# A change to a kernel

A Trainium2 kernel in Tile for eight cores. Each change is traced through the code before it is run; then its result is given, and at the end why.

## The inputs

From the reference program:

~~~python
D_MODEL = 1024
BATCH = 1
SEQ = 256
DEPTH = 1
ATTN_HEADS = 8
ATTN_WIDTH = D_MODEL // 2
ATTN_HEAD_DIM = ATTN_WIDTH // ATTN_HEADS
MLSTM_HEADS = 4
MLSTM_WIDTH = D_MODEL - ATTN_WIDTH
MLSTM_HEAD_DIM = MLSTM_WIDTH // MLSTM_HEADS
IN_COLS = 3 * ATTN_WIDTH + 2 * MLSTM_WIDTH
CONV_WIDTH = 4
MLSTM_CHUNK = 64
MOBA_BLOCK = 256
MOBA_TOPK = 3
MOBA_QCHUNK = 32
D_FF = ((8 * D_MODEL // 3 + 127) // 128) * 128
N_MOD = 9
EPS = 1e-6
kernel_name = 'hymba_moba_mlstm_macaron_adaln'
_first_inputs = setup_float32
_narrow_inputs = setup_float32
~~~

The reference program's inputs, by name, type and shape, before any split over the cores:

~~~text
x: bfloat16 [1, 256, 1024]
c: bfloat16 [1, 1024]
w_ada: bfloat16 [1, 1024, 9216]
b_ada: bfloat16 [1, 9216]
ffn1_norm: bfloat16 [1, 1024]
ffn1_w_gate: bfloat16 [1, 1024, 2816]
ffn1_w_up: bfloat16 [1, 1024, 2816]
ffn1_w_down: bfloat16 [1, 2816, 1024]
mix_norm: bfloat16 [1, 1024]
w_in: bfloat16 [1, 1024, 2560]
conv_w: bfloat16 [1, 4, 512]
conv_b: bfloat16 [1, 512]
w_q_m: bfloat16 [1, 4, 128, 128]
w_k_m: bfloat16 [1, 4, 128, 128]
w_v_m: bfloat16 [1, 4, 128, 128]
w_if: bfloat16 [1, 1536, 8]
b_if: bfloat16 [1, 8]
mlstm_norm: bfloat16 [1, 512]
mlstm_skip: bfloat16 [1, 512]
attn_norm: bfloat16 [1, 512]
w_out: bfloat16 [1, 1024, 1024]
ffn2_norm: bfloat16 [1, 1024]
ffn2_w_gate: bfloat16 [1, 1024, 2816]
ffn2_w_up: bfloat16 [1, 1024, 2816]
ffn2_w_down: bfloat16 [1, 2816, 1024]
final_norm: bfloat16 [1024]
~~~

## The kernel

This version passes the check below. Parts that the changes do not touch are left out, as marked.

~~~python
from concourse import bass, mybir
BF = mybir.dt.bfloat16
FH = mybir.dt.float16
F32 = mybir.dt.float32
I32 = mybir.dt.int32
AF = mybir.ActivationFunctionType
ALU = mybir.AluOpType
AX = mybir.AxisListType
ET = mybir.EngineType
ALL = ("core_a", "core_b", "hbm")
HEAD = ("core_a", "core_b")
EPS = 1e-6
def input_shard_spec():
    return {
        "c": (None, ALL),
        "w_ada": (None, ALL, None),
        "ffn1_w_gate": (None, None, ALL),
        "ffn1_w_up": (None, None, ALL),
        "ffn1_w_down": (None, ALL, None),
        "ffn2_w_gate": (None, None, ALL),
        "ffn2_w_up": (None, None, ALL),
        "ffn2_w_down": (None, ALL, None),
# ... lines 23 to 27 left out
        "w_if": (None, HEAD, None),
# ... lines 29 to 31 left out
def kernel(tc, ins, outs):
    nc = tc.nc
    G = [list(range(8))]
    V, S, PE, GP, SP = nc.vector, nc.scalar, nc.tensor, nc.gpsimd, nc.sync
    def after(dma, ev):
        tc.add_manual_dep(dma.ins, ev.ins.name, mybir.DependencyInfo(mybir.DependencyClass.Sync, mybir.DependencyReason.DATA), reason="load order")
# ... lines 38 to 40 left out
    ):
        def ps(name):
            return pa.tile([128, 512], F32, name=name, tag="a")
        def pst(name, dt=BF):
            return pa.tile([128, 1024], dt, name=name, tag="a")
        def T(name, shape, dt=F32):
            return sb.tile(list(shape), dt, name=name)
        ag1 = T("ag1", [128, 8, 16])
        ag2 = T("ag2", [128, 8, 8])
        ag3 = T("ag3", [128, 8, 16])
        ag4 = T("ag4", [128, 8, 32])
        r1 = [T(f"r1{h}", [128, 8, 128], BF) for h in "ab"]
        h2a = [T(f"h2{h}", [128, 8, 128], FH) for h in "ab"]
        gr = T("gr", [128, 8, 4])
        mixar = T("mixar", [64, 8, 32], BF)
        mixmr = T("mixmr", [128, 8, 32], BF)
        h3a = [T(f"h3{h}", [128, 8, 128], BF) for h in "ab"]
        r2 = [T(f"r2{h}", [128, 8, 128], BF) for h in "ab"]
        yall = [T(f"yall{h}", [32, 8, 512], BF) for h in "ab"]
        shared = [ag1, ag2, ag3, ag4, *r1, *h2a, gr, mixar, mixmr, *h3a, *r2, *yall]
        x_sb = T("x_sb", [128, 2, 1024], BF)
        ct = T("ct", [128, 1], BF)
        ada = T("ada", [128, 9216], BF)
        rows = T("rows", [104, 128], BF)
        wg1, wu1, wg2, wu2 = (T(n, [128, 8, 352], BF) for n in ("wg1", "wu1", "wg2", "wu2"))
        wd1, wd2 = (T(n, [128, 3, 1024], BF) for n in ("wd1", "wd2"))
        win = T("win", [128, 8, 448], BF)
        woa = T("woa", [64, 8, 1024], BF)
        wom = T("wom", [128, 4, 1024], BF)
        xown = T("xown", [32, 1024], BF)
        wqkv = T("wqkv", [128, 3, 128], BF)
        rows2 = T("rows2", [7, 128], BF)
        an_r = T("an_r", [8, 64], BF)
        wif = T("wif", [128, 3, 8], BF)
        bif = T("bif", [1, 8], BF)
        with (
            tc.collective(replica_groups=G, shared_outs=[t[:] for t in shared], sems=len(shared)) as cc,
            tc.manual_schedule(engines={ET.PE, ET.Activation, ET.DVE, ET.Pool, ET.SP}),
        ):
            sems = dict(zip([id(t) for t in shared], cc.sems))
            def exchange(dst, src, repeat=None, rearrange=None):
                kw = dict(repeat=repeat) if repeat else dict(rearrange=rearrange)
                s = sems[id(dst)]
                n = cc.remote_dma_broadcast_einops(dst[:], src, remote_sem=s, **kw)
                cc.wait_inc(s, n, acquire=[dst[:]])
            def allgather(dst, src):
                exchange(dst, src, repeat="R p f -> S p R f")
            def alltoall(dst, src):
                exchange(dst, src, rearrange="R p S f -> S p R f")
            x2d = ins["x"][0]
            wa = ins["w_ada"][0]
            def ld(dst, src, ev=None, eng=SP):
                d = eng.dma_start(out=dst, in_=src)
                if ev is not None:
                    after(d, ev)
                return d
            def kp(src):
                return src.rearrange("(k p) f -> p k f", p=128)
            def ld_ada(c0, c1, ev=None):
                ld(ada[:, c0 * 128:c1 * 128], wa[:, c0 * 128:c1 * 128], ev)
# ... lines 101 to 134 stand in the diff
                p = ps("warm")
# ... lines 136 to 148 stand in the diff
            def ada_piece(c0, c1, dst, nm, copy):
                p = ps(nm + "p")
                n = c1 - c0
                for j in range(n):
                    PE.matmul(p[:, j:j + 1], lhsT=ada[:, (c0 + j) * 128:(c0 + j + 1) * 128], rhs=ct[:], start=True, stop=True)
                snd = T(nm + "s", [128, n])
                e = copy(snd[:], p[:, 0:n])
                allgather(dst, snd[:])
                return e
            def ada_sum(c0, c1, src, nm):
                t = T(nm + "t", [128, c1 - c0])
                V.tensor_reduce(t[:], src[:].rearrange("p r c -> p c r"), axis=AX.X, op=ALU.add)
                V.tensor_tensor(mods[:, c0:c1], t[:], cons[:, c0:c1], ALU.add)
            def norm_scale(nm, sc_col, norm_col):
                t = T(nm, [128, 8])
                V.scalar_tensor_tensor(t[:], in0=mods[:, sc_col:sc_col + 8], scalar=1.0, in1=cons[:, norm_col:norm_col + 8], op0=ALU.add, op1=ALU.mult)
# ... lines 165 to 228 stand in the diff
                pd = {}
                def down(d, i):
                    f0, fs = FT[i]
                    if d not in pd:
                        pd[d] = ps(nm + "pd")
                    PE.matmul(pd[d][:, 0:256], lhsT=wd[0:fs, i, d * 128:(d + 1) * 128], rhs=act[0:fs, i, :], start=i == 0, stop=i == 2)
                for d in range(3):
                    down(d, 0)
                    down(d, 1)
                for d in range(3):
                    down(d, 2)
                ev = []
                for d in range(8):
                    if d >= 3:
                        for i in range(3):
                            down(d, i)
                    o = part[d // 4][:, :, (d % 4) * 32:(d % 4) * 32 + 32]
                    pv = pd[d][:, 0:256].rearrange("p (s t) -> p s t", s=8)
                    if d % 2:
                        e = V.tensor_scalar(o, pv, hg[:, d:d + 1], None, op0=ALU.mult)
                    else:
                        e = S.activation(o, pv, AF.Copy, scale=hg[:, d:d + 1])
# ... lines 251 to 256 stand in the diff
                for r in range(8):
                    PE.matmul(p[:, 0:128], lhsT=ident[:], rhs=recv[h][:, r, :], start=r == 0, stop=r == 7)
                return p
            def b3(ap):
                return ap.unsqueeze(2).to_broadcast([128, 4, 32])
            def r3(t):
                return t[:].unsqueeze(1).to_broadcast([128, 4, 32])
            def k3(ap):
                return ap.rearrange("p (k t) -> p k t", k=4)
            class Norm:
                def __init__(self, nm, A):
                    self.nm, self.A = nm, A
                    self.sq = T(nm + "sq", [128, 256], BF)
                    self.u = [T(f"{nm}u{h}", [128, 128]) for h in "ab"]
                    self.p = ps(nm + "ss")
                def half(self, x, h):
                    sl = slice(h * 128, h * 128 + 128)
                    S.activation(self.sq[:, sl], x[:, sl], AF.Square)
                    V.tensor_tensor(k3(self.u[h][:]), k3(x[:, sl]), b3(self.A[:, h * 4:h * 4 + 4]), ALU.mult)
                    for k in range(4 * h, 4 * h + 4):
                        PE.matmul(self.p[:, 0:32], lhsT=onesb[:], rhs=self.sq[:, k * 32:(k + 1) * 32], start=k == 0, stop=k == 7)
                def finish(self):
# ... lines 279 to 286 stand in the diff
                return e
            x0T = T("x0T", [128, 256])
            vec = T("vec", [128, 7])
            diag = T("diag", [128, 4, 128], BF)
            wT = T("wT", [128, 3, 128], BF)
            wif16 = T("wif16", [128, 3, 16], BF)
# ... lines 293 to 340 stand in the diff
            warm(16)
            def h2(k):
                return h2a[k // 4][:, :, (k % 4) * 32:(k % 4) * 32 + 32]
            def proj(p, c0, n):
                for k in range(8):
                    PE.matmul(p[0:n, 0:256], lhsT=win[:, k, c0:c0 + n], rhs=h2(k), start=k == 0, stop=k == 7)
# ... lines 347 to 366 stand in the diff
                PE.matmul(o, lhsT=xm[:, 4 + t * 128:132 + t * 128], rhs=wgate[:, 16:32], start=True, stop=False)
                PE.matmul(o, lhsT=onesb[0:1, :], rhs=b16[:], start=False, stop=False)
                PE.matmul(o, lhsT=xc[:, t * 128:(t + 1) * 128], rhs=wgate[:, 0:16], start=False, stop=True)
            gs = T("gs", [128, 8, 4])
            ev4 = V.tensor_copy(gs[:].rearrange("p s (t g) -> p t s g", t=2), p_g[:, 0:32].rearrange("p (t s g) -> p t s g", t=2, s=8))
# ... lines 372 to 390 stand in the diff
            for t in range(2):
                n = 128 * (t + 1)
                V.tensor_reduce(mx[:, t:t + 1], p_s[t][:, 0:n], axis=AX.X, op=ALU.max)
            V.tensor_scalar(mx[:], mx[:], -0.125, None, op0=ALU.mult)
# ... lines 395 to 525 stand in the diff
            V.tensor_scalar(g2p[:], mods[:, 40:48], 1.0, None, op0=ALU.add)
            for d in range(8):
                for r in range(4):
                    PE.matmul(p_w[d // 4][:, (d % 4) * 32:(d % 4) * 32 + 32], lhsT=wom[:, r, d * 128:(d + 1) * 128], rhs=mixmr[:, 2 * r, :], start=False, stop=d % 4 == 3 and r == 3, skip_group_check=True)
            x2 = T("x2", [128, 256])
            n3 = Norm("n3", A3)
            for h in range(2):
                sl = slice(h * 128, h * 128 + 128)
# ... lines 534 to 559 stand in the diff
~~~

## The check

Each version is built for the chip and then run in the instruction-level simulator with its race detector on. The run must end, and the outputs must be finite and agree with the reference within bounds. A version can fail by a data race, a semaphore race, a deadlock, NaN or inf, wrong values, a read of memory that it has not written, or a refusal by the build. The simulator fills memory that was never written with NaN and refuses most reads of bytes that still belong to an earlier tile. Tile gives a tile its slot at its first write; tiles of one tag take their slots in the order in which the code first writes them, while other ready work may be reordered; a deadlock over slots is found when the kernel is built.

## Change 1, to the kernel above

~~~diff
--- before.py
+++ after.py
@@ -101,34 +101,48 @@
             def ld_down(dst, src, ev=None):
                 ld(dst[:, 0:2, :], kp(src[0][0:256, :]), ev)
                 ld(dst[0:96, 2, :], src[0][256:352, :], ev)
+            S.preload_act_table_set("natural_log_exp_and_others")
+            ld_ada(0, 16)
+            ld(ct[:], ins["c"][0].rearrange("(p o) -> p o", o=1))
+            ld(rows[0:72, :], ins["b_ada"][0].rearrange("(r f) -> r f", f=128))
             ld(x_sb[:, 0, :], x2d[0:128, :])
             ld(x_sb[:, 1, :], x2d[128:256, :])
-            ld_ada(0, 16)
-            ld(ct[:], ins["c"][0].rearrange("(p o) -> p o", o=1), eng=S)
-            ld(rows[0:72, :], ins["b_ada"][0].rearrange("(r f) -> r f", f=128), eng=S)
             for i, n in enumerate(("ffn1_norm", "mix_norm", "ffn2_norm")):
-                ld(rows[72 + 8 * i:80 + 8 * i, :], ins[n][0].rearrange("(r f) -> r f", f=128), eng=S)
-            ld(rows[96:104, :], ins["final_norm"].rearrange("(r f) -> r f", f=128), eng=S)
-            ld(wg1[:], kp(ins["ffn1_w_gate"][0]))
-            S.preload_act_table_set("silu_and_others")
+                ld(rows[72 + 8 * i:80 + 8 * i, :], ins[n][0].rearrange("(r f) -> r f", f=128))
+            ld(rows[96:104, :], ins["final_norm"].rearrange("(r f) -> r f", f=128))
             ident = T("ident", [128, 128], BF)
             identh = T("identh", [128, 128], FH)
             identf = T("identf", [128, 128])
             onesb = T("onesb", [128, 128], BF)
-            onesf = T("onesf", [128, 128])
-            trif = T("trif", [128, 128])
+            onesf = T("onesf", [128, 256])
+            tri = T("tri", [128, 256])
+            ntri = T("ntri", [128, 256])
+            nones = T("nones", [1, 128])
             mask = T("mask", [128, 256], BF)
+            maskT = T("maskT", [128, 384], BF)
             xm = T("xm", [128, 260], FH)
+            vm = T("vm", [128, 2, 129], BF)
+            zrow = T("zrow", [1, 256])
+            epst = T("epst", [128, 1])
             dummy = T("dummy", [128, 256], BF)
+            V.memset(dummy[:], 0.0)
             GP.memset(ident[:], 0.0)
             GP.affine_select(ident[:], ident[:], pattern=[[1, 128]], compare_op=ALU.not_equal, fill=1.0, base=0, channel_multiplier=-1)
-            V.memset(dummy[:], 0.0)
+            V.memset(epst[:], EPS)
             V.memset(onesb[:], 1.0)
             V.memset(onesf[:], 1.0)
             V.memset(mask[:], 0.0)
+            V.memset(maskT[:], 0.0)
             V.memset(xm[:, 0:4], 0.0)
-            GP.affine_select(trif[:], onesf[:], pattern=[[1, 128]], compare_op=ALU.is_ge, fill=0.0, base=0, channel_multiplier=-1)
+            V.memset(vm[:, :, 128:129], 1.0)
+            V.memset(zrow[:], 0.0)
+            V.memset(nones[:], -1.0)
+            V.memset(ntri[:], -1.0)
+            GP.affine_select(tri[:], onesf[:], pattern=[[1, 256]], compare_op=ALU.is_ge, fill=0.0, base=0, channel_multiplier=-1)
+            GP.affine_select(ntri[:], ntri[:], pattern=[[1, 256]], compare_op=ALU.is_ge, fill=0.0, base=0, channel_multiplier=-1)
             GP.affine_select(mask[:, 128:256], mask[:, 128:256], pattern=[[-1, 128]], compare_op=ALU.is_ge, fill=-1e30, base=0, channel_multiplier=1)
+            GP.affine_select(maskT[:, 0:128], maskT[:, 0:128], pattern=[[1, 128]], compare_op=ALU.is_ge, fill=-1e30, base=0, channel_multiplier=-1)
+            GP.affine_select(maskT[:, 256:384], maskT[:, 256:384], pattern=[[1, 128]], compare_op=ALU.is_ge, fill=-1e30, base=0, channel_multiplier=-1)
             V.tensor_copy(identh[:], ident[:])
             V.tensor_copy(identf[:], ident[:])
             def warm(n):
@@ -136,13 +150,9 @@
                 for _ in range(n):
                     PE.matmul(p[:, 0:256], lhsT=dummy[:, 0:128], rhs=dummy[:], start=True, stop=True)
             def rsqrt(nm, src, scale, shape):
-                x, y, t = T(nm + "x", shape), T(nm + "y", shape), T(nm + "t", shape)
-                V.tensor_scalar(x[:], src, scale, EPS, op0=ALU.mult, op1=ALU.add)
-                V.tensor_scalar(y[:].bitcast(I32), x[:].bitcast(I32), -0.5, 1597463007.0, op0=ALU.mult, op1=ALU.add)
-                for _ in range(2):
-                    V.tensor_tensor(t[:], y[:], y[:], ALU.mult)
-                    V.scalar_tensor_tensor(t[:], in0=t[:], scalar=-0.5, in1=x[:], op0=ALU.mult, op1=ALU.mult)
-                    V.scalar_tensor_tensor(y[:], in0=t[:], scalar=1.5, in1=y[:], op0=ALU.add, op1=ALU.mult)
+                x, y = T(nm + "x", shape), T(nm + "y", shape)
+                S.activation(x[:], src, AF.Ln, scale=scale, bias=epst[0:shape[0], :])
+                S.activation(y[:], x[:], AF.Exp, scale=-0.5)
                 return y
             mods = T("mods", [128, 72])
             cons = T("cons", [128, 104])
@@ -165,64 +175,72 @@
                 return t
             ss = T("ss", [128, 2])
             junk = T("junk", [128, 2, 1024], BF)
-            S.activation(junk[:, 0, :], x_sb[:, 0, :], AF.Square, accum_out=ss[:, 0:1])
-            V.scalar_tensor_tensor(junk[:, 1, :], in0=x_sb[:, 1, :], scalar=1.0, in1=x_sb[:, 1, :], op0=ALU.mult, op1=ALU.mult, accum_out=ss[:, 1:2])
+            warm(10)
+            ev1 = ada_piece(0, 16, ag1, "ad1", V.tensor_copy)
+            V.scalar_tensor_tensor(junk[:, 0, :], in0=x_sb[:, 0, :], scalar=1.0, in1=x_sb[:, 0, :], op0=ALU.mult, op1=ALU.mult, accum_out=ss[:, 0:1])
+            S.activation(junk[:, 1, :], x_sb[:, 1, :], AF.Square, accum_out=ss[:, 1:2])
             rst = rsqrt("n1", ss[:], 1.0 / 1024, [128, 2])
-            warm(8)
-            ev1 = ada_piece(0, 16, ag1, "ad1", S.copy)
+            S.preload_act_table_set("silu_and_others")
+            ld(wg1[:, 0:4], kp(ins["ffn1_w_gate"][0])[:, 0:4], ev1)
+            ld(wg1[:, 4:8], kp(ins["ffn1_w_gate"][0])[:, 4:8], ev1)
+            ld(wu1[:], kp(ins["ffn1_w_up"][0]), ev1)
+            ld_ada(16, 24, ev1)
+            ld_down(wd1, ins["ffn1_w_down"], ev1)
+            warm(4)
             tpc = pst("consT")
             PE.transpose(tpc[:, 0:104], rows[:], ident[0:104, 0:104])
-            S.copy(cons[:], tpc[:, 0:104])
-            ld_ada(16, 24, ev1)
-            ld(wu1[:], kp(ins["ffn1_w_up"][0]), ev1)
-            ld_ada(24, 40, ev1)
-            ld_down(wd1, ins["ffn1_w_down"], ev1)
-            xn = T("xn", [128, 2, 1024], FH)
-            xT = [pst("xTa", FH), pst("xTb", FH)]
-            for t in range(2):
-                V.tensor_scalar(xn[:, t, :], x_sb[:, t, :], rst[:, t:t + 1], None, op0=ALU.mult)
-                for k in range(8):
-                    c0 = (k % 4) * 256 + t * 128
-                    PE.transpose(xT[k // 4][:, c0:c0 + 128], xn[:, t, k * 128:(k + 1) * 128], identh[:])
-            warm(14)
+            V.tensor_copy(cons[:], tpc[:, 0:104])
+            warm(6)
+            dg1 = T("dg1", [128, 2, 128], FH)
+            xT = [ps(f"xT{i}") for i in range(4)]
+            for t in range(2):
+                V.tensor_scalar(dg1[:, t, :], identh[:], rst[:, t:t + 1], None, op0=ALU.mult)
+            for k in range(8):
+                for t in range(2):
+                    c0 = (k % 2) * 256 + t * 128
+                    PE.matmul(xT[k // 2][:, c0:c0 + 128], lhsT=x_sb[:, t, k * 128:(k + 1) * 128], rhs=dg1[:, t, :], start=True, stop=True)
+            warm(4)
             pid = SP.partition_id()
             ld(xown[:], x2d[bass.ds(pid * 32, 32), :])
             wi = kp(ins["w_in"][0])
             for j, n in enumerate(("w_q_m", "w_k_m", "w_v_m")):
                 ld(wqkv[:, j, :], ins[n][0, 0])
+            ld(wif[:], ins["w_if"][0].rearrange("(w p) g -> p w g", p=128))
+            ld(bif[:], ins["b_if"][0:1, :])
             ld(rows2[0:4, :], ins["conv_w"][0])
             ld(rows2[4:5, :], ins["conv_b"][0:1, :])
             ld(rows2[5:6, :], ins["mlstm_skip"][0:1, :])
             ld(rows2[6:7, :], ins["mlstm_norm"][0:1, :])
             ld(an_r[:], ins["attn_norm"][0].rearrange("(r f) -> r f", f=64))
-            ld(wif[:], ins["w_if"][0].rearrange("(w p) g -> p w g", p=128))
-            ld(bif[:], ins["b_if"][0:1, :])
+            ld_ada(24, 40)
             ld(win[:, :, 0:128], wi[:, :, bass.ds(1536 + (pid // 2) * 128, 128)])
             ada_sum(0, 16, ag1, "ad1")
             A1 = norm_scale("A1", 8, 72)
             h1 = T("h1", [128, 8, 256], FH)
-            for k in range(8):
-                src = xT[k // 4][:, (k % 4) * 256:(k % 4) * 256 + 256]
-                if k % 2:
+            KORD = (0, 2, 1, 3, 4, 6, 5, 7)
+            for k in KORD:
+                src = xT[k // 2][:, (k % 2) * 256:(k % 2) * 256 + 256]
+                if k in (2, 3, 6, 7):
                     S.activation(h1[:, k, :], src, AF.Identity, scale=A1[:, k:k + 1], bias=mods[:, k:k + 1])
                 else:
                     V.tensor_scalar(h1[:, k, :], src, A1[:, k:k + 1], mods[:, k:k + 1], op0=ALU.mult, op1=ALU.add)
             FT = ((0, 128), (128, 128), (256, 96))
-            IDN = lambda ap: ap
-            def ffn(nm, rhs, wg, wu, wd, gcol, recv, mid=None, mid2=None):
+            def ffn(nm, rhs, kord, wg, wu, wd, gcol, recv, mid=None, mid2=None):
                 act = T(nm + "act", [128, 3, 256], BF)
                 sg = T(nm + "sg", [128, 3, 256])
+                pg = [ps(nm + "pg") for _ in FT]
                 for i, (f0, fs) in enumerate(FT):
-                    pg, pu = ps(nm + "pg"), ps(nm + "pu")
-                    for p, w in ((pg, wg), (pu, wu)):
-                        for k in range(8):
-                            PE.matmul(p[0:fs, 0:256], lhsT=w[:, k, f0:f0 + fs], rhs=rhs(k), start=k == 0, stop=k == 7)
-                    S.activation(sg[0:fs, i, :], pg[0:fs, 0:256], AF.Silu)
+                    for n, k in enumerate(kord):
+                        PE.matmul(pg[i][0:fs, 0:256], lhsT=wg[:, k, f0:f0 + fs], rhs=rhs(k), start=n == 0, stop=n == 7)
+                    S.activation(sg[0:fs, i, :], pg[i][0:fs, 0:256], AF.Silu)
+                S.preload_act_table_set("natural_log_exp_and_others")
+                for i, (f0, fs) in enumerate(FT):
+                    pu = ps(nm + "pu")
+                    for n, k in enumerate(kord):
+                        PE.matmul(pu[0:fs, 0:256], lhsT=wu[:, k, f0:f0 + fs], rhs=rhs(k), start=n == 0, stop=n == 7)
                     V.tensor_tensor(act[0:fs, i, :], sg[0:fs, i, :], pu[0:fs, 0:256], ALU.mult)
                     if i == 0 and mid:
                         mid()
-                if mid2:
-                    mid2()
                 hg = T(nm + "hg", [128, 8])
                 V.tensor_scalar(hg[:], mods[:, gcol:gcol + 8], 1.0, 0.5, op0=ALU.add, op1=ALU.mult)
                 part = [T(f"{nm}part{h}", [128, 8, 128], BF) for h in "ab"]
@@ -251,6 +269,8 @@
                     if d % 4 == 3:
                         alltoall(recv[d // 4], part[d // 4][:])
                         ev.append(e)
+                    if d == 3 and mid2:
+                        mid2()
                 return ev
             def recv_sum(nm, recv, h):
                 p = ps(nm + "pr")
@@ -279,8 +299,10 @@
                     self.r = rsqrt(self.nm, self.p[:, 0:32], 1.0 / 1024, [128, 32])
             def norm_send(n, shcol, dst, dt):
                 n.finish()
+                S.preload_act_table_set("silu_and_others")
                 for h in range(2):
                     V.tensor_tensor(k3(n.u[h][:]), k3(n.u[h][:]), r3(n.r), ALU.mult)
+                for h in range(2):
                     o = T(f"{n.nm}h{h}", [128, 128], dt)
                     e = V.tensor_tensor(k3(o[:]), k3(n.u[h][:]), b3(mods[:, shcol + h * 4:shcol + h * 4 + 4]), ALU.add)
                     allgather(dst[h], o[:])
@@ -293,48 +315,52 @@
             b16 = T("b16", [1, 16], BF)
             wgate = T("wgate", [128, 32], BF)
             anT = T("anT", [64, 8])
-            def f1_mid():
-                ada_piece(16, 24, ag2, "ad2", S.copy)
-            def f1_mid2():
-                ada_sum(16, 24, ag2, "ad2")
-                ada_piece(24, 40, ag3, "ad3", S.copy)
-            ev2 = ffn("f1", lambda k: h1[:, k, :], wg1, wu1, wd1, 16, r1, f1_mid, f1_mid2)
-            for c0, n, off in ((128, 64, pid * 64), (192, 64, 1024 + pid * 64), (256, 64, 512 + pid * 64), (320, 128, 2048 + (pid // 2) * 128)):
-                ld(win[:, :, c0:c0 + n], wi[:, :, bass.ds(off, n)], ev2[1])
-            tp = pst("prep")
-            for k in range(8):
-                PE.transpose(tp[:, k * 32:(k + 1) * 32], xown[:, k * 128:(k + 1) * 128], ident[0:32, 0:32])
-            for j in range(3):
-                PE.transpose(tp[:, 256 + j * 128:384 + j * 128], wqkv[:, j, :], ident[:])
-            PE.transpose(tp[:, 640:647], rows2[:], ident[0:7, 0:7])
-            PE.transpose(tp[0:64, 648:656], an_r[:], ident[0:8, 0:8])
-            V.tensor_copy(x0T[:], tp[:, 0:256])
-            S.copy(wT[:].rearrange("p a b -> p (a b)"), tp[:, 256:640])
-            V.tensor_copy(vec[:], tp[:, 640:647])
-            V.tensor_copy(anT[:], tp[0:64, 648:656])
             w16 = wif16[:].rearrange("p w (h d g) -> p w h d g", h=4, d=2)
             wv8 = wif[:].rearrange("p w (g h) -> p w h g", g=2)
             bi16 = b16[:].rearrange("p (h d g) -> p h d g", h=4, d=2)
             bi8 = bif[:].rearrange("p (g h) -> p h g", g=2)
-            for d in range(2):
-                for w in range(3):
-                    V.tensor_copy(w16[:, w, :, d, :], wv8[:, w])
-                V.tensor_scalar(bi16[:, :, d, :], bi8, 0.25, None, op0=ALU.mult)
-            ada_sum(24, 40, ag3, "ad3")
-            A2 = norm_scale("A2", 32, 80)
+            def f1_mid():
+                ada_piece(16, 24, ag2, "ad2", S.copy)
+                for d in range(2):
+                    for w in range(3):
+                        V.tensor_copy(w16[:, w, :, d, :], wv8[:, w])
+                    V.tensor_scalar(bi16[:, :, d, :], bi8, 0.25, None, op0=ALU.mult)
+            def f1_mid2():
+                ada_piece(24, 40, ag3, "ad3", S.copy)
+            ev2 = ffn("f1", lambda k: h1[:, k, :], KORD, wg1, wu1, wd1, 16, r1, f1_mid, f1_mid2)
+            def ld_win(c0, n, off, ev):
+                ld(win[:, :, c0:c0 + n], wi[:, :, bass.ds(off, n)], ev)
+            ld_win(320, 128, 2048 + (pid // 2) * 128, ev2[1])
+            ld_win(128, 64, pid * 64, ev2[1])
+            tp = pst("prep")
+            for j in range(3):
+                PE.transpose(tp[:, 256 + j * 128:384 + j * 128], wqkv[:, j, :], ident[:])
+            for k in range(8):
+                PE.transpose(tp[:, k * 32:(k + 1) * 32], xown[:, k * 128:(k + 1) * 128], ident[0:32, 0:32])
+            PE.transpose(tp[:, 640:647], rows2[:], ident[0:7, 0:7])
+            PE.transpose(tp[0:64, 648:656], an_r[:], ident[0:8, 0:8])
+            S.copy(wT[:].rearrange("p a b -> p (a b)"), tp[:, 256:640])
+            V.tensor_copy(x0T[:], tp[:, 0:256])
+            V.tensor_copy(vec[:], tp[:, 640:647])
+            V.tensor_copy(anT[:], tp[0:64, 648:656])
+            x1 = T("x1", [128, 256])
+            A2 = T("A2", [128, 8])
+            n2 = Norm("n2", A2)
+            for h in range(2):
+                p = recv_sum("f1", r1, h)
+                V.tensor_tensor(x1[:, h * 128:h * 128 + 128], p[:, 0:128], x0T[:, h * 128:h * 128 + 128], ALU.add)
+                if h == 0:
+                    ada_sum(24, 40, ag3, "ad3")
+                    V.scalar_tensor_tensor(A2[:], in0=mods[:, 32:40], scalar=1.0, in1=cons[:, 80:88], op0=ALU.add, op1=ALU.mult)
+                n2.half(x1, h)
+            ev3 = norm_send(n2, 24, h2a, FH)
+            ld_win(192, 64, 1024 + pid * 64, ev3)
+            ld_win(256, 64, 512 + pid * 64, ev3)
+            ld_ada(40, 72, ev3)
             pw = ps("pwc")
             PE.matmul(pw[:, 0:16], lhsT=wT[:, 0, :], rhs=wif16[:, 0, :], start=True, stop=False)
             PE.matmul(pw[:, 0:16], lhsT=wT[:, 1, :], rhs=wif16[:, 1, :], start=False, stop=True)
             PE.matmul(pw[:, 16:32], lhsT=wT[:, 2, :], rhs=wif16[:, 2, :], start=True, stop=True)
-            warm(6)
-            x1 = T("x1", [128, 256])
-            n2 = Norm("n2", A2)
-            for h in range(2):
-                p = recv_sum("f1", r1, h)
-                V.tensor_tensor(x1[:, h * 128:h * 128 + 128], p[:, 0:128], x0T[:, h * 128:h * 128 + 128], ALU.add)
-                n2.half(x1, h)
-            ev3 = norm_send(n2, 24, h2a, FH)
-            ld_ada(40, 72, ev3)
             S.copy(wgate[:], pw[:, 0:32])
             for j in range(4):
                 V.tensor_scalar(diag[:, j, :], ident[:], vec[:, j:j + 1], None, op0=ALU.mult)
@@ -347,20 +373,20 @@
             p_x = ps("p_x")
             proj(p_x, 0, 128)
             V.tensor_copy(xm[:, 4:260], p_x[:, 0:256])
-            p_qv = ps("p_qv")
-            proj(p_qv, 128, 128)
-            qv = T("qv", [128, 256], BF)
-            S.copy(qv[:], p_qv[:, 0:256])
+            p_z = ps("p_z")
+            proj(p_z, 320, 128)
+            zs = T("zs", [128, 256])
+            S.activation(zs[:], p_z[:, 0:256], AF.Silu)
             p_c = ps("p_c")
             for j in range(4):
                 PE.matmul(p_c[:, 0:256], lhsT=diag[:, j, :], rhs=xm[:, 1 + j:257 + j], start=j == 0, stop=j == 3)
             xc = T("xc", [128, 256], BF)
             S.activation(xc[:], p_c[:, 0:256], AF.Silu, bias=vec[:, 4:5])
             S.preload_act_table_set("natural_log_exp_and_others")
-            p_k = ps("p_k")
-            proj(p_k, 256, 64)
-            kT = T("kT", [64, 256], BF)
-            V.tensor_copy(kT[:], p_k[0:64, 0:256])
+            p_qv = ps("p_qv")
+            proj(p_qv, 128, 128)
+            qv = T("qv", [128, 256], BF)
+            V.tensor_copy(qv[:], p_qv[:, 0:256])
             p_g = ps("p_g")
             for t in range(2):
                 o = p_g[:, t * 16:(t + 1) * 16]
@@ -372,19 +398,58 @@
             alltoall(gr, gs[:])
             ld(woa[:], ins["w_out"][0][0:512, :].rearrange("(r p) f -> p r f", p=64), ev4)
             ld(wom[:], kp(ins["w_out"][0][512:1024, :]), ev4)
-            ev_wo = ld(wg2[:], kp(ins["ffn2_w_gate"][0]), ev4)
             p_m = ps("p_m")
             PE.matmul(p_m[:, 0:256], lhsT=wqkv[:, 0, :], rhs=xc[:], start=True, stop=True)
             PE.matmul(p_m[:, 256:512], lhsT=wqkv[:, 1, :], rhs=xc[:], start=True, stop=True)
+            qm = T("qm", [128, 256], BF)
+            km = T("km", [128, 256], BF)
+            S.activation(km[:], p_m[:, 256:512], AF.Copy, scale=128.0 ** -0.5)
+            S.copy(qm[:], p_m[:, 0:256])
+            p_k = ps("p_k")
+            proj(p_k, 256, 64)
+            kT = T("kT", [64, 256], BF)
+            V.tensor_copy(kT[:], p_k[0:64, 0:256])
+            p_vm = ps("p_vm")
+            for t in range(2):
+                PE.matmul(p_vm[:, t * 128:(t + 1) * 128], lhsT=xm[:, 4 + t * 128:132 + t * 128], rhs=wqkv[:, 2, :], start=True, stop=True)
+            S.copy(vm[:, :, 0:128], p_vm[:, 0:256].rearrange("p (a b) -> p a b", a=2))
+            p_ms = ps("p_ms")
+            PE.matmul(p_ms[:, 0:256], lhsT=km[:, 0:128], rhs=qm[:], start=True, stop=True)
+            PE.matmul(p_ms[:, 256:384], lhsT=km[:, 128:256], rhs=qm[:, 128:256], start=True, stop=True)
+            p_W = ps("p_W")
+            PE.matmul(p_W[:, 0:384], lhsT=ident[:], rhs=maskT[:], start=True, stop=False, skip_group_check=True)
             p_s = [ps("p_s0"), ps("p_s1")]
             for t in range(2):
                 n = 128 * (t + 1)
                 PE.matmul(p_s[t][:, 0:n], lhsT=ident[:], rhs=mask[:, 256 - n:256], start=True, stop=False)
                 PE.matmul(p_s[t][:, 0:n], lhsT=qv[0:64, t * 128:(t + 1) * 128], rhs=kT[:, 0:n], start=False, stop=True)
-            qm = T("qm", [128, 256], BF)
-            km = T("km", [128, 256], BF)
-            S.activation(km[:], p_m[:, 256:512], AF.Copy, scale=128.0 ** -0.5)
-            V.tensor_copy(qm[:], p_m[:, 0:256])
+            tv = pst("vT")
+            for t in range(2):
+                PE.transpose(tv[:, t * 64:(t + 1) * 64], qv[64:128, t * 128:(t + 1) * 128], ident[64:128, 64:128])
+            v = T("v", [128, 2, 64], BF)
+            S.copy(v[:].rearrange("p a b -> p (a b)"), tv[:, 0:128])
+            g4 = T("g4", [128, 2, 2])
+            mn, ab, el, acol = (T(n, [128, 2]) for n in ("mn", "ab", "el", "acol"))
+            V.tensor_reduce(g4[:].rearrange("p a b -> p (a b)"), gr[:].rearrange("p (r d) f -> p d f r", d=2)[:, 0], axis=AX.X, op=ALU.add)
+            fcol, icol = g4[:, :, 1], g4[:, :, 0]
+            S.activation(ab[:], fcol, AF.Abs)
+            S.activation(el[:], ab[:], AF.Exp, scale=-1.0)
+            S.activation(el[:], el[:], AF.Ln, bias=1.0)
+            V.tensor_scalar(mn[:], fcol, 0.0, None, op0=ALU.min)
+            p_r = ps("p_r")
+            p_F = ps("p_F")
+            def row(lhsT, rhs, start, stop):
+                PE.matmul(p_r[0:1, 0:256], lhsT=lhsT[:, 0:1], rhs=rhs[:, 0:256], start=start, stop=False, skip_group_check=True)
+                PE.matmul(p_r[0:1, 128:256], lhsT=lhsT[:, 1:2], rhs=rhs[:, 0:128], start=False, stop=stop, skip_group_check=True)
+            def col(m, rhs, start, stop):
+                PE.matmul(p_F[:, 0:2], lhsT=m[:, 0:128], rhs=rhs[:], start=start, stop=False, skip_group_check=True)
+                PE.matmul(p_F[:, 1:2], lhsT=m[:, 128:256], rhs=rhs[:, 0:1], start=False, stop=stop, skip_group_check=True)
+            row(mn, ntri, True, False)
+            for t in range(2):
+                PE.matmul(p_r[0:1, t * 128:t * 128 + 128], lhsT=g4[:, t, 0:1], rhs=identf[:], start=False, stop=False, skip_group_check=True)
+            col(tri, mn, True, False)
+            row(el, tri, False, True)
+            col(ntri, el, False, True)
             mx = T("mx", [128, 2])
             rsum = T("rsum", [128, 2])
             prob = T("prob", [128, 2, 256], BF)
@@ -395,131 +460,87 @@
             for t in range(2):
                 n = 128 * (t + 1)
                 S.activation(prob[:, t, 0:n], p_s[t][:, 0:n], AF.Exp, scale=0.125, bias=mx[:, t:t + 1], accum_out=rsum[:, t:t + 1])
-            p_vm = ps("p_vm")
-            for t in range(2):
-                PE.matmul(p_vm[:, t * 128:(t + 1) * 128], lhsT=xm[:, 4 + t * 128:132 + t * 128], rhs=wqkv[:, 2, :], start=True, stop=True)
-            tv = pst("vT")
-            for t in range(2):
-                PE.transpose(tv[:, t * 64:(t + 1) * 64], qv[64:128, t * 128:(t + 1) * 128], ident[64:128, 64:128])
-            g4 = T("g4", [128, 2, 2])
-            mn, na, el, lf, acol, rm, nM, emt = (T(n, [128, 2]) for n in ("mn", "na", "el", "lf", "acol", "rm", "nM", "emt"))
-            V.tensor_reduce(g4[:].rearrange("p a b -> p (a b)"), gr[:].rearrange("p (r d) f -> p d f r", d=2)[:, 0], axis=AX.X, op=ALU.add)
-            fcol, icol = g4[:, :, 1], g4[:, :, 0]
-            V.tensor_scalar(mn[:], fcol, 0.0, None, op0=ALU.min)
-            V.scalar_tensor_tensor(na[:], in0=mn[:], scalar=2.0, in1=fcol, op0=ALU.mult, op1=ALU.subtract)
-            S.activation(el[:], na[:], AF.Exp)
-            S.activation(el[:], el[:], AF.Ln, bias=1.0)
-            V.tensor_tensor(lf[:], mn[:], el[:], ALU.subtract)
-            vm = T("vm", [128, 2, 128], BF)
-            v = T("v", [128, 2, 64], BF)
-            S.copy(v[:].rearrange("p a b -> p (a b)"), tv[:, 0:128])
-            S.copy(vm[:].rearrange("p a b -> p (a b)"), p_vm[:, 0:256])
+            mrow = T("mrow", [1, 256])
+            V.tensor_tensor_scan(mrow[:], p_r[0:1, 0:256], zrow[:], 0.0, ALU.max, ALU.max)
+            V.tensor_tensor(acol[:], icol, p_F[:, 0:2], ALU.subtract)
+            PE.matmul(p_W[:, 0:256], lhsT=nones[:], rhs=mrow[:], start=False, stop=False, skip_group_check=True)
+            PE.matmul(p_W[:, 256:384], lhsT=nones[:], rhs=mrow[:, 128:256], start=False, stop=True, skip_group_check=True)
+            for t in range(2):
+                PE.matmul(p_F[:, t:t + 1], lhsT=mrow[:, t * 128:t * 128 + 128], rhs=onesf[0:1, 0:1], start=False, stop=True, skip_group_check=True)
+            W = T("W", [128, 384])
+            em2 = T("em2", [128, 2])
+            S.activation(W[:, 0:256], p_W[:, 0:256], AF.Exp, bias=acol[:, 0:1])
+            S.activation(W[:, 256:384], p_W[:, 256:384], AF.Exp, bias=acol[:, 1:2])
+            S.activation(em2[:], p_F[:, 0:2], AF.Exp, scale=-2.0)
             V.reciprocal(rsum[:], rsum[:])
             for t in range(2):
                 n = 128 * (t + 1)
                 V.tensor_scalar(prob[:, t, 0:n], prob[:, t, 0:n], rsum[:, t:t + 1], None, op0=ALU.mult)
-            p_F = ps("p_F")
-            PE.matmul(p_F[:, 0:2], lhsT=trif[:], rhs=lf[:], start=True, stop=False)
-            PE.matmul(p_F[:, 1:2], lhsT=onesf[:], rhs=lf[:, 0:1], start=False, stop=True)
-            V.tensor_tensor(acol[:], icol, p_F[:, 0:2], ALU.subtract)
-            dga = T("dga", [128, 256])
-            for t in range(2):
-                V.tensor_scalar(dga[:, t * 128:(t + 1) * 128], identf[:], acol[:, t:t + 1], None, op0=ALU.mult)
-            p_ms = ps("p_ms")
-            PE.matmul(p_ms[:, 0:128], lhsT=qm[:, 0:128], rhs=km[:, 0:128], start=True, stop=True)
-            PE.matmul(p_ms[:, 128:384], lhsT=qm[:, 128:256], rhs=km[:], start=True, stop=True)
             tpp = pst("probT")
             PE.transpose(tpp[:, 0:128], prob[:, 0, 0:128], ident[:])
             PE.transpose(tpp[:, 128:256], prob[:, 1, 0:128], ident[:])
             PE.transpose(tpp[:, 256:384], prob[:, 1, 128:256], ident[:])
+            ada_piece(40, 72, ag4, "ad4", S.copy)
+            sT = T("sT", [128, 384], BF)
+            V.tensor_tensor(sT[:, 0:256], p_ms[:, 0:256], W[:, 0:256], ALU.mult)
+            V.tensor_tensor(sT[:, 256:384], p_ms[:, 256:384], W[:, 256:384], ALU.mult)
             prT = T("prT", [128, 384], BF)
             S.copy(prT[:], tpp[:, 0:384])
-            p_A = [ps("p_A0"), ps("p_A1")]
-            for t in range(2):
-                n = 128 * (t + 1)
-                PE.matmul(p_A[t][:, 0:n], lhsT=ident[:], rhs=mask[:, 256 - n:256], start=True, stop=False)
-                PE.matmul(p_A[t][:, 0:n], lhsT=onesf[:], rhs=dga[:, 0:n], start=False, stop=True)
+            p_n = [ps("p_n0"), ps("p_n1")]
+            PE.matmul(p_n[0][:, 0:129], lhsT=sT[:, 0:128], rhs=vm[:, 0, :], start=True, stop=True)
+            PE.matmul(p_n[1][:, 0:129], lhsT=sT[:, 128:256], rhs=vm[:, 0, :], start=True, stop=False)
+            PE.matmul(p_n[1][:, 0:129], lhsT=sT[:, 256:384], rhs=vm[:, 1, :], start=False, stop=True)
             p_o = ps("p_o")
             PE.matmul(p_o[0:64, 0:256], lhsT=v[:, 0, :], rhs=prT[:, 0:256], start=True, stop=False)
             PE.matmul(p_o[0:64, 128:256], lhsT=v[:, 1, :], rhs=prT[:, 256:384], start=False, stop=True)
-            for t in range(2):
-                V.tensor_reduce(rm[:, t:t + 1], p_A[t][:, 0:128 * (t + 1)], axis=AX.X, op=ALU.max)
-            V.tensor_scalar(nM[:], rm[:], -1.0, 0.0, op0=ALU.mult, op1=ALU.min)
-            V.tensor_tensor(rm[:], nM[:], p_F[:, 0:2], ALU.subtract)
-            W = T("W", [128, 384])
-            for t in range(2):
-                S.activation(W[:, t * 128:t * 128 + 128 * (t + 1)], p_A[t][:, 0:128 * (t + 1)], AF.Exp, bias=nM[:, t:t + 1])
-            S.activation(emt[:], rm[:], AF.Exp)
-            S.preload_act_table_set("silu_and_others")
+            st6, mv, d2, den = T("st6", [128, 2, 6]), T("mv", [128, 2, 2]), T("d2", [128, 2]), T("den", [128, 2])
+            for t in range(2):
+                V.bn_stats(st6[:, t, :], p_n[t][:, 0:128])
+                V.tensor_copy(den[:, t:t + 1], p_n[t][:, 128:129])
+                V.bn_aggr(mv[:, t, :], st6[:, t, :])
+            V.tensor_tensor(d2[:], den[:], den[:], ALU.mult)
+            V.tensor_tensor(d2[:], d2[:], em2[:], ALU.max)
+            V.scalar_tensor_tensor(d2[:], in0=d2[:], scalar=EPS, in1=mv[:, :, 1], op0=ALU.mult, op1=ALU.add)
+            lnl, rl = T("lnl", [128, 2]), T("rl", [128, 2])
+            S.activation(lnl[:], d2[:], AF.Ln)
+            S.activation(rl[:], lnl[:], AF.Exp, scale=-0.5)
+            numc = T("numc", [128, 128], BF)
+            V.tensor_scalar(numc[:], p_n[1][:, 0:128], mv[:, 1, 0:1], None, op0=ALU.subtract)
+            hn = T("hn", [128, 2, 128], BF)
+            V.tensor_scalar(hn[:, 0, :], p_n[0][:, 0:128], mv[:, 0, 0:1], rl[:, 0:1], op0=ALU.subtract, op1=ALU.mult)
+            S.activation(hn[:, 1, :], numc[:], AF.Copy, scale=rl[:, 1:2])
             mixa = T("mixa", [64, 256], BF)
-            S.copy(mixa[:], p_o[0:64, 0:256])
+            ev6 = S.copy(mixa[:], p_o[0:64, 0:256])
             alltoall(mixar, mixa[:].rearrange("p (s t) -> p s t", s=8))
-            p_z = ps("p_z")
-            proj(p_z, 320, 128)
-            sW = T("sW", [128, 384], BF)
-            den = T("den", [128, 2])
-            for t in range(2):
-                sl = slice(t * 128, t * 128 + 128 * (t + 1))
-                V.scalar_tensor_tensor(sW[:, sl], in0=p_ms[:, sl], scalar=1.0, in1=W[:, sl], op0=ALU.mult, op1=ALU.mult, accum_out=den[:, t:t + 1])
-            tps = pst("sWT")
-            for j in range(3):
-                PE.transpose(tps[:, j * 128:(j + 1) * 128], sW[:, j * 128:(j + 1) * 128], ident[:])
-            sT = T("sT", [128, 384], BF)
-            S.copy(sT[:], tps[:, 0:384])
-            dn, t1 = T("dn", [128, 2]), T("t1", [128, 2])
-            V.scalar_tensor_tensor(dn[:], in0=den[:], scalar=-1.0, in1=emt[:], op0=ALU.mult, op1=ALU.max)
-            V.tensor_tensor(dn[:], dn[:], den[:], ALU.max)
-            V.reciprocal(dn[:], dn[:])
-            V.tensor_tensor(t1[:], dn[:], dn[:], ALU.mult)
-            zs, zn = T("zs", [128, 256]), T("zn", [128, 256])
-            S.activation(zs[:], p_z[:, 0:256], AF.Silu)
-            p_n = [ps("p_n0"), ps("p_n1")]
-            st6, mv = T("st6", [128, 2, 6]), T("mv", [128, 2, 2])
-            for t in range(2):
-                PE.matmul(p_n[t][:, 0:128], lhsT=sT[:, t * 128:(t + 1) * 128], rhs=vm[:, 0, :], start=True, stop=t == 0)
-                if t:
-                    PE.matmul(p_n[t][:, 0:128], lhsT=sT[:, 256:384], rhs=vm[:, 1, :], start=False, stop=True)
-                V.bn_stats(st6[:, t, :], p_n[t][:, 0:128])
-                V.bn_aggr(mv[:, t, :], st6[:, t, :])
+            ld(wg2[:], kp(ins["ffn2_w_gate"][0]), ev6)
+            zn = T("zn", [128, 256])
+            V.scalar_tensor_tensor(zn[:], in0=xc[:], scalar=vec[:, 5:6], in1=zs[:], op0=ALU.mult, op1=ALU.mult)
+            V.tensor_scalar(zs[:], zs[:], vec[:, 6:7], None, op0=ALU.mult)
+            tpn = [pst("hnT0"), pst("hnT1")]
+            om = T("om", [128, 256])
+            mixm = T("mixm", [128, 256], BF)
+            for t in range(2):
+                sl = slice(t * 128, t * 128 + 128)
+                PE.transpose(tpn[t][:, 0:128], hn[:, t, :], ident[:])
+                V.tensor_tensor(om[:, sl], tpn[t][:, 0:128], zs[:, sl], ALU.mult)
+                ev5 = V.tensor_tensor(mixm[:, sl], om[:, sl], zn[:, sl], ALU.add)
+            alltoall(mixmr, mixm[:].rearrange("p (s t) -> p s t", s=8))
+            ld(wu2[:], kp(ins["ffn2_w_up"][0]), ev5)
             sqa = T("sqa", [64, 256], BF)
             s3 = sqa[:].rearrange("p (r t) -> p r t", r=8)
             S.activation(s3, mixar[:], AF.Square)
             p_a = ps("p_a")
             for r in range(8):
                 PE.matmul(p_a[0:64, 0:32], lhsT=onesb[0:64, 0:64], rhs=sqa[:, r * 32:(r + 1) * 32], start=r == 0, stop=r == 7)
-            V.tensor_tensor(t1[:], t1[:], mv[:, :, 1], ALU.mult)
-            rl = rsqrt("ln", t1[:], 1.0, [128, 2])
-            V.tensor_tensor(rl[:], rl[:], dn[:], ALU.mult)
-            hn = T("hn", [128, 2, 128], BF)
-            tpn = pst("hnT")
-            for t in range(2):
-                V.tensor_scalar(hn[:, t, :], p_n[t][:, 0:128], mv[:, t, 0:1], rl[:, t:t + 1], op0=ALU.subtract, op1=ALU.mult)
-                PE.transpose(tpn[:, t * 128:(t + 1) * 128], hn[:, t, :], ident[:])
-            V.tensor_scalar(zn[:], xc[:], vec[:, 5:6], None, op0=ALU.mult)
-            om = T("om", [128, 256])
-            mixm = T("mixm", [128, 256], BF)
-            V.scalar_tensor_tensor(om[:], in0=tpn[:, 0:256], scalar=vec[:, 6:7], in1=zn[:], op0=ALU.mult, op1=ALU.add)
-            ev5 = V.tensor_tensor(mixm[:], om[:], zs[:], ALU.mult)
-            alltoall(mixmr, mixm[:].rearrange("p (s t) -> p s t", s=8))
-            ld(wu2[:], kp(ins["ffn2_w_up"][0]), ev5)
-            ld_down(wd2, ins["ffn2_w_down"], ev5)
-            ra = rsqrt("na", p_a[0:64, 0:32], 1.0 / 512, [64, 32]) if False else None
-            xa, ya, ta = T("nax", [64, 32]), T("nay", [64, 32]), T("nat", [64, 32])
-            V.tensor_scalar(xa[:], p_a[0:64, 0:32], 1.0 / 512, EPS, op0=ALU.mult, op1=ALU.add)
-            V.tensor_scalar(ya[:].bitcast(I32), xa[:].bitcast(I32), -0.5, 1597463007.0, op0=ALU.mult, op1=ALU.add)
-            for _ in range(2):
-                V.tensor_tensor(ta[:], ya[:], ya[:], ALU.mult)
-                V.scalar_tensor_tensor(ta[:], in0=ta[:], scalar=-0.5, in1=xa[:], op0=ALU.mult, op1=ALU.mult)
-                V.scalar_tensor_tensor(ya[:], in0=ta[:], scalar=1.5, in1=ya[:], op0=ALU.add, op1=ALU.mult)
+            ra = rsqrt("na", p_a[0:64, 0:32], 1.0 / 512, [64, 32])
             oan = T("oan", [64, 8, 32])
             oab = T("oab", [64, 8, 32], BF)
             V.tensor_tensor(oan[:], mixar[:], anT[:].unsqueeze(2).to_broadcast([64, 8, 32]), ALU.mult)
-            V.tensor_tensor(oab[:], oan[:], ya[:].unsqueeze(1).to_broadcast([64, 8, 32]), ALU.mult)
+            V.tensor_tensor(oab[:], oan[:], ra[:].unsqueeze(1).to_broadcast([64, 8, 32]), ALU.mult)
             p_w = [ps("p_w0"), ps("p_w1")]
             for d in range(8):
                 for r in range(8):
                     PE.matmul(p_w[d // 4][:, (d % 4) * 32:(d % 4) * 32 + 32], lhsT=woa[:, r, d * 128:(d + 1) * 128], rhs=oab[:, r, :], start=d % 4 == 0 and r == 0, stop=False, skip_group_check=True)
-            ada_piece(40, 72, ag4, "ad4", S.copy)
             ada_sum(40, 72, ag4, "ad4")
             A3 = norm_scale("A3", 56, 88)
             g2p = T("g2p", [128, 8])
@@ -534,26 +555,32 @@
                 V.tensor_tensor(k3(x2[:, sl]), k3(p_w[h][:, 0:128]), b3(g2p[:, h * 4:h * 4 + 4]), ALU.mult)
                 V.tensor_tensor(x2[:, sl], x2[:, sl], x1[:, sl], ALU.add)
                 n3.half(x2, h)
-            norm_send(n3, 48, h3a, BF)
+            ev7 = norm_send(n3, 48, h3a, BF)
+            ld_down(wd2, ins["ffn2_w_down"], ev7)
             warm(24)
-            ffn("f2", lambda k: h3a[k // 4][:, :, (k % 4) * 32:(k % 4) * 32 + 32], wg2, wu2, wd2, 64, r2)
+            ffn("f2", lambda k: h3a[k // 4][:, :, (k % 4) * 32:(k % 4) * 32 + 32], range(8), wg2, wu2, wd2, 64, r2)
             x3 = T("x3", [128, 256])
-            nf = Norm("nf", cons[:, 96:104])
+            sq = T("sq", [128, 256], BF)
+            u = T("u", [128, 256], BF)
+            p_t = ps("p_t")
+            tp = [pst("yTa"), pst("yTb")]
             warm(12)
             for h in range(2):
+                sl = slice(h * 128, h * 128 + 128)
                 p = recv_sum("f2", r2, h)
-                V.tensor_tensor(x3[:, h * 128:h * 128 + 128], p[:, 0:128], x2[:, h * 128:h * 128 + 128], ALU.add)
-                nf.half(x3, h)
-            nf.finish()
-            y = T("y", [128, 256], BF)
-            for h in range(2):
-                V.tensor_tensor(k3(y[:, h * 128:h * 128 + 128]), k3(nf.u[h][:]), r3(nf.r), ALU.mult)
-                tp = pst("yT")
+                V.tensor_tensor(x3[:, sl], p[:, 0:128], x2[:, sl], ALU.add)
+                S.activation(sq[:, sl], x3[:, sl], AF.Square)
+                V.tensor_tensor(k3(u[:, sl]), k3(x3[:, sl]), b3(cons[:, 96 + 4 * h:100 + 4 * h]), ALU.mult)
+                for k in range(4 * h, 4 * h + 4):
+                    PE.matmul(p_t[0:32, 0:1], lhsT=sq[:, k * 32:(k + 1) * 32], rhs=onesb[:, 0:1], start=k == 0, stop=k == 7)
                 for k in range(4):
                     kk = h * 4 + k
-                    PE.transpose(tp[0:32, k * 128:(k + 1) * 128], y[:, kk * 32:(kk + 1) * 32], ident[:])
-                yt = T(f"yt{h}", [32, 512], BF)
-                S.copy(yt[:], tp[0:32, 0:512])
-                allgather(yall[h], yt[:])
+                    PE.transpose(tp[h][0:32, k * 128:(k + 1) * 128], u[:, kk * 32:(kk + 1) * 32], ident[:])
+            rf = rsqrt("nf", p_t[0:32, 0:1], 1.0 / 1024, [32, 1])
+            yt = [T(f"yt{h}", [32, 512], BF) for h in range(2)]
+            V.tensor_scalar(yt[0][:], tp[0][0:32, 0:512], rf[:, 0:1], None, op0=ALU.mult)
+            S.activation(yt[1][:], tp[1][0:32, 0:512], AF.Copy, scale=rf[:, 0:1])
+            for h in range(2):
+                allgather(yall[h], yt[h][:])
             for h in range(2):
                 SP.dma_start(out=outs[0][0][:, h * 512:(h + 1) * 512].rearrange("(r p) f -> p r f", p=32), in_=yall[h][:])
~~~

### Trace

1. The hunks, in order.
   - Load hunk: the load order changes and everything goes to SP. New SBUF tiles are `tri`, `ntri`, `nones`, `maskT`, `zrow` and `epst`; `vm` moves up and widens to 129 columns; `onesf` widens to 256. `wg1` loads later, in halves.
   - `rsqrt` hunk: two ScalarE activations, the first with bias `epst`, replace the DVE iteration.
   - Start and `ffn` hunk: x is transposed by matmul against `dg1` into four PSUM tiles of tag "a". The `h1` order becomes `KORD`. `ffn` does all gate matmuls first (three `pg` tiles), then the up ones. The `mid2` call before `hg` goes away.
   - Down hunk: `mid2()` is now called after d == 3.
   - `norm_send` hunk: a table preload is added and the loop is split.
   - f1 hunk: new bodies for `f1_mid` and `f1_mid2`; `A2` is built inside the h loop; some loads move.
   - Projection hunk: the order p_x, p_z, p_c, p_qv.
   - mLSTM and attention hunks: the gate math uses `p_r`, `p_F`, `p_W`, `mrow`; `ada_piece(40, 72)` moves up.
   - Tail hunk: `nf` is inlined with `p_t`, `yTa`, `yTb`.

2. Are the `rows` loads complete? The lines write 0:72, then 72:80, 80:88, 88:96, then 96:104. The transpose reads 104 rows. Complete.

3. New constants. `V.memset(epst[:], EPS)` precedes `rsqrt("n1", ...)` and supplies `epst[0:128, :]`. For "na" the slice is `epst[0:64, :]` and for "nf" `epst[0:32, :]`. `maskT` is memset over 384 columns, then 0:128 and 256:384 are masked; columns 128:256 stay 0, which is correct for keys 0..127 against queries 128..255. `vm[:, :, 128:129]` is set early and 0:128 by `S.copy(vm[:, :, 0:128], ...)`. `tri` is a full write from `onesf`, and `ntri` is memset before its select. Each is written before its first read.

4. xT indices. For k=0, c0 is 0 and 128 in `xT[0]`; for k=3, 256 and 384 in `xT[1]`; for k=7, 256 and 384 in `xT[3]`. Each group is a single start/stop matmul, so a second start clearing has_written bits in the bank loses no sum. `h1` reads `(k % 2) * 256` onward, 256 columns, in agreement. `KORD` has all eight k, and `start=n == 0` follows the order of issue.

5. Does each column of `mods` have a writer before its reader? The Trainium skill does not say how `mods` is laid out, so the calls are listed. `mods` is `T("mods", [128, 72])`, and its only writer in the printed code is `V.tensor_tensor(mods[:, c0:c1], t[:], cons[:, c0:c1], ALU.add)` inside `ada_sum`.
   - `ada_sum(0, 16, ag1, "ad1")` stands before A1: columns 0..15.
   - The diff removes `ada_sum(16, 24, ag2, "ad2")` from `f1_mid2`.
   - `ada_sum(24, 40, ag3, "ad3")` stands at h == 0 of the n2 loop: columns 24..39.
   - `ada_sum(40, 72, ag4, "ad4")` stands before A3: columns 40..71.
   Columns 16..23 are left.

6. Is `ada_sum(16, 24)` added back elsewhere? The new `f1_mid` has `ada_piece(16, 24, ag2, "ad2", S.copy)` followed by the `w16` and `bi16` copies. The new `f1_mid2` has only `ada_piece(24, 40, ag3, "ad3", S.copy)`. `ada_piece` sends into `ag2` and does not touch `mods`. As a check that nothing is elided, the new side of that hunk counts to 52 lines, matching its header `+315,52`; the `ffn` hunk counts to 72, matching `+175,72`. The base lines between the hunks (229 to 250, 257 to 278) are printed and hold no such call.

7. Who reads columns 16..23? The call is `ffn("f1", ..., wd1, 16, r1, ...)`, so gcol = 16 and `V.tensor_scalar(hg[:], mods[:, gcol:gcol + 8], 1.0, 0.5, op0=ALU.add, op1=ALU.mult)` reads `mods[:, 16:24]`. In the earlier version `mid2()` ran just before this line and wrote them. Now nothing writes them, on any schedule. Those 8 fp32 columns on 128 partitions hold the fill for unwritten memory, NaN. `hg` would scale every `part` tile, then r1, x1 and all that follows. The gathered `ag2` is consumed by nobody.

8. Remaining reads of `mods`. A1 reads 8:16, its shift 0:8; A2 reads 32:40 after its sum in the same h == 0 branch, ahead of `n2.half`; `norm_send(n2, 24, ...)` reads 24:32; `g2p` 40:48; n3 48:64; f2 gate 64:72. All are covered.

9. Do the PSUM tiles of tag "a" fit before the faulty read? The count of slots is in left-out lines, and eight banks is the hardware ceiling. `xT` holds four; `warm` has no reader; `pg` takes three; `pu` comes one at a time as `act` drains it; `ad2p` is drained by `S.copy`. The `xT` tiles drain through `h1`, which depends on `ag1` and not on the `pg` tiles. No cycle appears.

10. Later PSUM pressure: at `p_F` the live tiles are p_ms, p_W, p_s0, p_s1, vT, p_r, p_F, at most seven. At `ad4p`, p_ms is still wanted by `sT`, but that needs only W, whose inputs come earlier on PE. No wait on `ad4p` leads back, so no cycle is seen.

11. The mLSTM accumulations. `row(mn, ntri, True, False)` covers 0:256 with start, and later adds have no start; `col` covers 0:2 likewise. After el is added, the scan reads `p_r[0:1, 0:256]` from PSUM with `zrow` in SBUF, one PSUM tensor input, within the limit of one that the Trainium skill's PSUM page gives for VectorE. `p_F` is later extended without start on columns whose bits are set, so it adds. Consistent.

12. Forecast. The certain fault, and the first met in dataflow, is the read of `mods[:, 16:24]` by `hg` in f1, whose writer was deleted. NaN further on would be its consequence, so a report of NaN (E) is the nearest alternative; the cause is a read of never-written bytes. No earlier refusal by the build was found on the printed lines.

Verdict before the run: it reads memory that it has not written, or goes out of bounds (chance of passing: 3 in 100).

### Result

The version read memory that it had not written, or went out of bounds.

~~~text
concourse.bass_interp.WorkerFailure: Worker process crashed during simulation: 1 (exit code 1), 2 (exit code 1), 3 (exit code 1), 4 (exit code 1), 5 (exit code 1), 6 (exit code 1), 7 (exit code 1), 8 (exit code 1)
Worker 1 raised RuntimeError: Attempt to read data for sbuf tensor mods_194 (id: 57) accessed memory that's uninitialized
(The other workers' errors are in this exception's `raised`, and on stderr.)
~~~

## Trying a fix

Step 7 of the trace found this fault: `mods_194` in the message is the tile `mods`, whose columns 16:24 `hg` reads unwritten. A repair must supply `ada_sum(16, 24, ag2, "ad2")` before `hg`; the new `f1_mid2` runs after d == 3, too late to hold it.

~~~diff
--- before.py
+++ after.py
@@ -242,4 +242,6 @@
                     if i == 0 and mid:
                         mid()
+                if mid:
+                    ada_sum(16, 24, ag2, "ad2")
                 hg = T(nm + "hg", [128, 8])
                 V.tensor_scalar(hg[:], mods[:, gcol:gcol + 8], 1.0, 0.5, op0=ALU.add, op1=ALU.mult)
~~~

Only f1 passes `mid`, and its `ada_piece(16, 24)` has been issued by then, so the sum waits on sends that no core holds back and fills the eight columns before `hg`. It adds one [128, 8] SBUF tile and no PSUM tile. The larger risk is a second fault hidden behind this one, in the new table use or the rewritten mLSTM arithmetic; the printed lines show none. Chance of passing: 77 in 100.

The patched version passed the check.

The run confirms that the sum ahead of `hg` is enough for the check, though the patched version was not run on a chip. The patch cures the fault: `hg` now scales by computed gate values. The end of `f1_mid` could hold the sum too, but the later `act` products would queue behind the gather on VectorE. No hunk was tested alone.

## Why change 1 failed

Every column of a tile that a VectorE instruction reads, as `hg` does here, needs an instruction that writes it first; gathering its inputs into another tile does not count. The rule comes from the code and the check. Before the change, `mid2()` ran directly before `hg` and made the sum. No chip was run; by the code, `hg` would be computed there from whatever SBUF held, and it scales every f1 output.

The trace in hindsight. Steps 5 to 7 decided it: they listed the `ada_sum` ranges, found the gap and tied it to `hg`, and they hold. Step 12 forecast the read and named NaN as the nearest alternative; the message settles it as the read. Steps 9 and 10 on PSUM slots rested on the pool's left-out lines; the patched version, with the same PSUM tiles, passed the build and the run, which supports them. The runs showed no second fault.

To carry over. When a change moves or splits calls that each fill a column range of one shared tile, list the ranges still written and compare them with every range read, including those passed as an argument such as `gcol`.
